# A change to a kernel

A Trainium2 kernel in raw Bass. Each change is traced through the code before it is run; then its result is given, and at the end why.

## The inputs

From the reference program:

~~~python
D_MODEL = 1024
BATCH = 1
SEQ = 512
DEPTH = 1
CONV_WIDTH = D_MODEL
CONV_TAPS = 3
POOL_WIDTH = D_MODEL
POOL_WINDOWS = (2, 4, 8, 16)
N_POOL_GROUPS = len(POOL_WINDOWS)
POOL_GROUP = POOL_WIDTH // N_POOL_GROUPS
N_BRANCHES = 2
IN_COLS = 3 * CONV_WIDTH + POOL_WIDTH + N_BRANCHES * D_MODEL
PEER_HEADS = 8
N_KEYS = 128
N_EXPERTS = N_KEYS * N_KEYS
PEER_TOPK = 16
QUERY_DIM = 256
HALF_QUERY = QUERY_DIM // 2
TOKEN_CHUNK = 128
EPS = 1e-6
kernel_name = "hybrid_shortconv_pool_peer_block"
_drawn_inputs = setup_inputs
def setup_inputs(seed: int = 0) -> dict:
    key = jax.random.key(seed)
    ks = jax.random.split(key, 18)
    f32 = jnp.float32
    L, D = DEPTH, D_MODEL
    nrm = lambda k, shape, sc: (jax.random.normal(k, shape, f32) * sc)
    return {
        "x": jax.random.normal(ks[0], (BATCH, SEQ, D), f32),
        "norm_mix_g": 1.0 + nrm(ks[1], (L, D), 0.02),
        "w_in": nrm(ks[2], (L, D, IN_COLS), D ** -0.5),
        "conv_w": nrm(ks[3], (L, CONV_TAPS, CONV_WIDTH), CONV_TAPS ** -0.5),
        "w_conv_out": nrm(ks[4], (L, CONV_WIDTH, D), CONV_WIDTH ** -0.5),
        "pool_w": nrm(ks[5], (L, N_POOL_GROUPS, POOL_GROUP, POOL_GROUP), POOL_GROUP ** -0.5),
        "pool_scale": 1.0 + nrm(ks[6], (L, POOL_WIDTH), 0.02),
        "w_pool_out": nrm(ks[7], (L, POOL_WIDTH, D), POOL_WIDTH ** -0.5),
        "w_out": nrm(ks[8], (L, D, D), D ** -0.5),
        "norm_ffn_g": 1.0 + nrm(ks[9], (L, D), 0.02),
        "w_query": nrm(ks[10], (L, D, PEER_HEADS * QUERY_DIM), D ** -0.5),
        "sub_keys": nrm(ks[11], (L, PEER_HEADS, 2, N_KEYS, HALF_QUERY), HALF_QUERY ** -0.5),
        "expert_u": nrm(ks[12], (L, N_EXPERTS, D), D ** -0.5),
        "expert_v": nrm(ks[13], (L, N_EXPERTS, D), 0.5),
        "norm_final_g": 1.0 + nrm(ks[14], (D,), 0.02),
    }
def setup_inputs(seed=0):
    import zlib
    import numpy as np
    out = dict(_drawn_inputs(seed))
    spreads = {}
    factors = {}
    for name, (base, spread) in spreads.items():
        noise = np.random.default_rng([zlib.crc32(name.encode()), seed]).standard_normal(out[name].shape)
        drawn = base * np.exp(spread * noise) if base else spread * noise
        out[name] = __import__('jax').numpy.asarray(drawn.astype(out[name].dtype))
    for name, factor in factors.items():
        out[name] = (out[name] * factor).astype(out[name].dtype)
    return out
~~~

## The kernel

This version passes the check below. Parts that the changes do not touch are left out, as marked.

~~~python
from contextlib import ExitStack
import numpy as np
import concourse.bass as bass
import concourse.mybir as mybir
F32, F32R, U32 = mybir.dt.float32, mybir.dt.float32r, mybir.dt.uint32
BF16 = mybir.dt.bfloat16
F16 = mybir.dt.float16
ALU, ACT, AX = mybir.AluOpType, mybir.ActivationFunctionType, mybir.AxisListType
P = 128
T = 512
D = 1024
NB = D // P
TAPS = 3
WINDOWS = (2, 4, 8, 16)
PAD = max(WINDOWS)
HEADS = 8
TOPK = 16
KEYS = 128
HALVES = 2 * HEADS
CHUNKS = T // P
EPS = 1e-6
X_PARTS = 4
RAW_GROUPS = 2
WARM_PRODUCTS = 24
HALF = D // 2
SLOTS = 4
ALIGN = 128
LOWEST = -3.4028234663852886e38
N_IN, N_POOL = 4 * NB, len(WINDOWS)
AT_POOL = N_IN
AT_GATE = AT_POOL + N_POOL
AT_OUT = AT_GATE + 4 * NB
AT_QUERY = AT_OUT + NB
AT_U = AT_QUERY + HALVES
AT_V = AT_U + KEYS
N_TILES = AT_V + KEYS
# ... lines 37 to 43 stand in the diff
SPREAD = P // SHARED
DU = DT - EXTRA
DENSE = slice(GT, T - EXTRA)
U_ROWS = PAIRS + EXTRA
ROW_SLOTS = 4
TOP_A, LOW_B = 4, 4
WIDE = TOP_A * TOPK
CANDS = WIDE + (TOPK - TOP_A) * LOW_B
PAIRS_OF_HEADS = HEADS // 2
ONEHOT_AT = 15
TURN_AT = 13
ROUND = 2
TOKENS_PER_ROUND = 64
ROUNDS = DT // TOKENS_PER_ROUND
PLAIN_AT = ONEHOT_AT + ROUND * ROUNDS
U_STEPS = KEYS // SLOTS
TOKENS_PER_GROUP = 4
GROUPS_PER_ROUND = TOKENS_PER_ROUND // TOKENS_PER_GROUP
MASKED = 16
MASKS = DT // MASKED
MASKS_X = -(-EXTRA // MASKED)
THREE_PARTS = MASKED * MASKS_X
MASKS_PER_ROUND = TOKENS_PER_ROUND // MASKED
BATCH = 2 * MASKED
HIGH, LOW = 8, 16
GATE_PARTS = 2
# ... lines 70 to 78 stand in the diff
def early_tile(k):
    step, b = divmod(k, len(EARLY_TILES))
# ... lines 81 to 96 stand in the diff
ROWS_V = (DOTS_TOPK + sum(DOTS_BEFORE) + ROUNDS * sum(DOTS_ROUND) + (U_STEPS - 1 - PLAIN_AT) * sum(DOTS_PLAIN))
# ... lines 98 to 105 stand in the diff
DOTS_LEFT = U_ROWS - ROWS_V
DOT_TILES = -(-2 * DOTS_LEFT // 3)
GELU_GROUP = (SLOTS + DOT_TILES - 1) // SLOTS
PIECE = 32
N_PIECES = DT // PIECE
BLOCK = 4
E2_BLOCK = BLOCK * SLOTS
G_FIRST = (2 * SLOTS - 1, SLOTS)
USES_GATE = NB
USES_OUT = USES_GATE + NB
USES_QUERY = USES_OUT + NB // SLOTS
USES_U = USES_QUERY + HALVES // SLOTS
USES_V = USES_U + U_STEPS
COL_G_MIX, COL_G_FFN, COL_SCALE, COL_CONV = 0, 8, 16, 24
COL_INV = COL_CONV + TAPS * NB
N_PARAMS = COL_INV + PAD
V_BANK = (6, 4, 0, 2)
FINAL_TILES = 3
def g_spans(block):
    first = SLOTS * (BLOCK * block - KEPT_STEPS)
    if first >= 0:
        return ((first, first + E2_BLOCK),)
    if first + E2_BLOCK <= 0:
        return ((first + KEYS, first + KEYS + E2_BLOCK),)
# ... lines 130 to 135 left out
def u_row(q):
    if EXTRA_FIRST <= q < EXTRA_END:
        return True, q - EXTRA_FIRST
    return False, q if q < EXTRA_FIRST else q - EXTRA
def ds(i, n=1):
    return bass.ds(i, n)
class MemoryMap:
    def __init__(self, nc, at):
        self.nc, self.at = nc, at
    def __call__(self, name, shape, dtype=F32):
        size = (2 if dtype in (BF16, F16) else 4) * int(np.prod(shape[1:]))
        tensor = self.nc.alloc_sbuf_tensor_at(name, shape, dtype, offset=self.at)
        self.at += -(-size // ALIGN) * ALIGN
        return tensor
class Chain:
# ... lines 151 to 155 left out
    def leave(self, passes):
        assert self.count == self.per_pass, (self.count, self.per_pass)
# ... lines 158 to 171 left out
def build(nc, x_t, params_d, w_in_d, pool_d, gate_d, w_out_d, query_d, keys_d, u_d, v_d, u_rows, gain_d, out_d,
          act_dram, g_dram, index_dram, extra_dram, x_rows_dram, early_dram):
    ctx = ExitStack()
    with ctx:
        fixed = MemoryMap(nc, -(-nc.sbuf_base // ALIGN) * ALIGN)
        h_at = fixed.at
        h_t = fixed("h_t", [P, NB, T])
        w_raw = fixed("w_raw", [P, SLOTS, D])
        w_hi = fixed("w_hi", [P, SLOTS, D], F32R)
        w_lo = fixed("w_lo", [P, SLOTS, D], F32R)
# ... lines 182 to 184 left out
        scratch_at = fixed.at
# ... lines 186 to 192 left out
        ones = fixed("ones", [P, P])
# ... lines 194 to 198 left out
        front = MemoryMap(nc, fixed.at)
# ... lines 200 to 205 left out
        in_loop = MemoryMap(nc, front.at)
# ... lines 207 to 215 left out
        gate_loop = MemoryMap(nc, front.at)
# ... lines 217 to 220 left out
        peer = MemoryMap(nc, fixed.at)
# ... lines 222 to 224 left out
        rest = MemoryMap(nc, peer.at)
# ... lines 226 to 234 left out
        xn_full = MemoryMap(nc, rest.at)("xn_full", [P, NB, T])
        rows = rest("rows", [P, ROW_SLOTS, D])
        x_tok = rest("x_tok", [P, D])
        dots = rest("dots", [P, PAIRS])
        after_topk = MemoryMap(nc, rest.at)
        masks_at = rest.at
        out_tok = after_topk("out_tok", [P, D])
# ... lines 242 to 252 left out
        x_last = MemoryMap(nc, fixed.at)("x_last", [P, D])
        small = MemoryMap(nc, masks_at + 2 * (1 + EXTRA_PARTS) * MASKED * KEYS)
        expert_last = small("expert_last", [P, PAIRS], U32)
        expert_extra = small("expert_extra", [P, EXTRA], U32)
        dots_extra = small("dots_extra", [P, EXTRA])
        extra_t = small("extra_t", [P, THREE_PARTS])
        extra_rows = expert_last[:].bitcast(F32)
        gate_x = small("gate_x", [P, EXTRA_PARTS, THREE_PARTS], BF16)
        low_hot = small("low_hot", [P, MASKED, LOW, 2], F16)
        low_hot_x = low_hot[:].bitcast(BF16)
        assert small.at <= nc.sbuf_usable_end and small.at >= max(rest.at, after_topk.at)
        beside_xn = MemoryMap(nc, xn_at)
        x_extra = [beside_xn(f"x_extra{k}", [P, NB, T])[:, :, 0:GT] for k in range(X_BUFFERS)]
        assert beside_xn.at <= scratch_at
        assert max(rest.at, after_topk.at) <= nc.sbuf_usable_end and gate_loop.at <= nc.sbuf_usable_end
        g_build = MemoryMap(nc, fixed.at)
        in_scratch = MemoryMap(nc, scratch_at)
        e1_b = in_scratch("e1_b", [P, DT], F16)
        e2_high = in_scratch("e2_high", [P, DT], F16)
        e2_low = in_scratch("e2_low", [P, DT], F16)
        gate_b = in_scratch("gate_b", [P, GATE_PARTS, DT], F16)
        assert in_scratch.at <= scratch_at + 4 * 2 * T
        e2_shifted = MemoryMap(nc, row_stat_at)("e2_shifted", [P, DT], U32)
        in_row_stat = MemoryMap(nc, row_stat_at)
        high_hot = in_row_stat("high_hot", [P, MASKED, HIGH, 2], F16)
        gated_hot = in_row_stat("gated_hot", [P, EXTRA_PARTS, MASKED, HIGH, 2], F16)
        gated_hot_x = gated_hot[:].bitcast(BF16)
        high_hot_x = high_hot[:].bitcast(BF16)
        assert in_row_stat.at <= row_stat_at + 4 * T
        mask_regions = (g_build.at, masks_at)
        masks = [MemoryMap(nc, at)(f"masks{k}", [P, 1 + GATE_PARTS, MASKED // 2, KEYS, 2], F16)
                 for k, at in enumerate(mask_regions)]
        masks_x = [MemoryMap(nc, at)(f"masks_x{k}", [P, 1 + EXTRA_PARTS, MASKED // 2, KEYS, 2], BF16)
                   for k, at in enumerate(mask_regions)]
        g_build.at += 2 * (1 + EXTRA_PARTS) * MASKED * KEYS
        g_sb = g_build("g_sb", [P, 2, KEYS, PIECE])
# ... lines 289 to 295 stand in the diff
        xn_part = MemoryMap(nc, xn_at)
        g_in = [region(f"g_in{k}", [P, N_PIECES, E2_BLOCK, PIECE])
                for k, region in enumerate((v_part, xn_part))]
        gain = xn_part("gain", [P, D])
        assert xn_part.at <= scratch_at
        a_f = v_part("a_f", [P, 2, DT])
        a_hi = v_part("a_hi", [P, SLOTS, DT], F32R)
        a_lo = v_part("a_lo", [P, SLOTS, DT], F32R)
        assert v_part.at <= peer.at
        def kept_at(k, b):
            if k == 0:
                return act_in[:, b, :]
            if k == 1:
                if b < 2:
                    return (e1, e2)[b][:].rearrange("p c h r -> p (c h r)")[:, 0:DT]
                return (gate_t, gate_rest)[b - 2][:]
            if k < KEPT_STEPS - 1:
                return kept[:, k - 2, b, :]
            return act_out[:, b, :]
        def final_sum(c, half):
            if c == 0:
                return out_tok[:, half * T:(half + 1) * T]
            return bank[V_BANK[c] + half][:]
        squares = MemoryMap(nc, xn_at)("squares", [P, NB, T])
        out_sb = MemoryMap(nc, h_at)("out_sb", [P, CHUNKS, D])
# ... lines 321 to 352 left out
        turned, turned_copied = sem("turned"), sem("turned_copied")
# ... lines 354 to 376 left out
        early_loaded = [sem(f"early_loaded{k}") for k in range(EARLY_BUFFERS)]
        early_high, early_low = sem("early_high"), sem("early_low")
        early_stored = [sem(f"early_stored{k}") for k in range(EARLY_BUFFERS)]
# ... lines 380 to 395 left out
        def _(sp):
# ... lines 397 to 401 left out
            def load_all(source, first, count, start=0):
                with sp.Fori(start // SLOTS, count // SLOTS) as i:
# ... lines 404 to 465 left out
        def _(pool):
            pool.memset(ones[:], 1.0).then_inc(consts, 1)
# ... lines 468 to 482 left out
            def load_early(k):
                pool.dma_start(early_raw[k % EARLY_BUFFERS][:], u_d[early_tile(k), :, :]
                               ).then_inc(early_loaded[k % EARLY_BUFFERS], 16)
            def store_early(k):
                pool.wait_ge(early_low, k + 2)
                pool.dma_start(early_dram[k, :, :], early_raw[k % EARLY_BUFFERS][:]
                               ).then_inc(early_stored[k % EARLY_BUFFERS], 16)
            def store_x(g):
                at = P - EXTRA + g * SHARED
                pool.dma_start(x_rows_dram[g * SHARED:(g + 1) * SHARED, :, :],
                               x_last[at:at + SHARED, :].unsqueeze(1).broadcast_to([SHARED, SPREAD, D])
# ... lines 494 to 499 left out
            for k in range(EARLY_BUFFERS):
                load_early(k)
            for k in range(N_EARLY):
                store_early(k)
                if k + EARLY_BUFFERS < N_EARLY:
                    pool.wait_ge(early_stored[k % EARLY_BUFFERS], 16 * (k // EARLY_BUFFERS + 1))
                    load_early(k + EARLY_BUFFERS)
# ... lines 507 to 511 left out
            for q in range(U_ROWS):
                if q == EXTRA_SHOWN:
                    pool.wait_ge(last_ready_index, 1)
                    pool.dma_start(index_dram, expert_last[P - EXTRA:, :]).then_inc(index_stored, 16)
# ... lines 516 to 525 left out
                if q in X_STORED:
                    store_x(X_STORED.index(q))
                if q in X_LOADED:
                    pool.wait_ge(x_rows_stored, 16 * EXTRA_GROUPS)
                    load_extra(X_LOADED.index(q))
# ... lines 531 to 544 left out
        def _(act):
            def load_root_table(count):
                act.activation(warm[:, count - 1:count], ones[:, 0:1], ACT.Sqrt).then_inc(warmed, 1)
# ... lines 548 to 550 left out
            def split_weight(n, slot, times):
# ... lines 552 to 554 left out
                act.activation(w_hi[:, slot, :], w_raw[:, slot, :], ACT.Copy).then_inc(hi_done, 1)
# ... lines 556 to 563 left out
            for j in range(NB):
                if j % (NB // X_PARTS) == 0:
                    act.wait_ge(x_loaded[j * X_PARTS // NB], 16)
                act.activation(xg_hi[j], h_t[:, j, :], ACT.Copy,
                               scale=params[:, COL_G_MIX + j:COL_G_MIX + j + 1]).then_inc(xg_h, 1)
                if j == 0:
                    act.wait_ge(half_loaded, 16)
                    act.activation(w_hi[:, 0, 0:HALF], w_raw[:, 0, 0:HALF], ACT.Copy).then_inc(half_hi, 1)
                if j == NB // 2 - 1:
                    act.wait_ge(raw_loaded[0], 16)
                    act.activation(w_hi[:, 0, HALF:], w_raw[:, 0, HALF:], ACT.Copy).then_inc(hi_done, 1)
# ... lines 575 to 581 left out
            act.activation(row_stat[:], bank[5][:], ACT.Copy).then_inc(spread_copied, 1)
            def norm_block(j):
                act.wait_ge(xn_f, j + 1)
                act.activation(xn_hi[:, j, :], scratch[:, j % 2, :], ACT.Copy).then_inc(xn_h, 1)
            def pool_hi(i):
                act.wait_ge(pf_ready, i + 1)
                act.activation(mix_hi[:, ds(i), :].rearrange("p o t -> p (o t)"), pool_f[:], ACT.Copy
                               ).then_inc(ph_ready, 1)
            def early_split(i, k):
                act.wait_ge(early_loaded[k], 16 * (i - (RAW_GROUPS - 1)))
                act.wait_ge(early_low, EARLY_BUFFERS * (i - RAW_GROUPS) + (k + 1))
                act.activation(early_hi[:], early_raw[k][:], ACT.Copy).then_inc(early_high, 1)
            def u_high(i):
                act.wait_ge(uf_ready, i + 1)
                act.activation(u_hi[:, ds(i), :].rearrange("p o t -> p (o t)"), u_f[:], ACT.Copy).then_inc(uh_ready, 1)
            for i in range(RAW_GROUPS):
                split_weight(SLOTS * i + 4, 0, i + 2)
                pool_hi(i)
                for j in range(4 * i, 2 + 6 * i):
                    norm_block(j)
                for b in range(1, SLOTS):
                    split_weight(SLOTS * i + 4 + b, b, i + 2)
                u_high(i)
                if i == 0:
                    norm_block(2)
                    norm_block(3)
            with act.Fori(RAW_GROUPS, NB) as i:
                act.wait_ge(job_done, SLOTS * i + 1)
                act.activation(p_pad[:, PAD:], bank[0][:], ACT.Copy).then_inc(p_copied, 1)
                early_split(i, 0)
                split_weight(SLOTS * i + 4, 0, i + 2)
                act.wait_ge(job_done, SLOTS * i + 2)
                act.activation(c_sb[:], bank[1][:], ACT.Copy).then_inc(c_copied, 1)
# ... lines 615 to 624 stand in the diff
                    j = 2 * g + jo
                    act.activation(mix_hi[:, j, :], bank[4 + 2 * (g % 2) + jo][:], ACT.Copy,
                                   scale=params[:, COL_SCALE + j:COL_SCALE + j + 1]).then_inc(mh_ready, 1)
                split_weight(AT_GATE + g, g, NB + 2)
            for k in range(EARLY_BUFFERS):
                act.wait_ge(early_stored[k], 16 * EARLY_BLOCKS)
            with act.Fori(0, NB) as i:
                for b, sig in ((0, sig_a), (1, sig_b)):
                    act.wait_ge(job_done, SLOTS * i + (AT_GATE + b + 1))
                    act.activation(sig[:], bank[b][:], ACT.Sigmoid).then_inc(sigmoids, 1)
                    split_weight(SLOTS * i + (AT_GATE + SLOTS + b), b, i + (NB + 3))
                for b in (2, 3):
                    split_weight(SLOTS * i + (AT_GATE + SLOTS + b), b, i + (NB + 3))
                act.wait_ge(gf_ready, i + 1)
                act.activation(merged_hi[:, ds(i), :], scratch[:, 0, :], ACT.Copy).then_inc(gh_ready, 1)
            load_root_table(2)
            with act.Fori(0, NB // SLOTS) as i:
                for b in range(SLOTS):
                    split_weight(SLOTS * i + (AT_OUT + SLOTS + b), b, i + (2 * NB + 3))
                    act.wait_ge(h_ready, SLOTS * i + (b + 1))
                    act.activation(scratch[:, b % 2, :], h_t[:, ds(SLOTS * i + b), :], ACT.Square).then_inc(squared, 1)
                    act.activation(xn_hi[:, ds(SLOTS * i + b), :], h_t[:, ds(SLOTS * i + b), :], ACT.Copy,
                                   scale=params[:, ds(SLOTS * i + (COL_G_FFN + b))]).then_inc(xg_h, 1)
            def copy_scores(i, b):
                act.wait_ge(scored, SLOTS * i + (b + 1))
                act.activation(scores[:, :, ds(SLOTS * i + b), :].rearrange("p c o n -> p c (o n)"),
                               bank[4 + b][:].rearrange("p (c n) -> p c n", c=CHUNKS),
                               ACT.Copy).then_inc(scores_ready, 1)
            def query_tile(i, b):
                act.wait_ge(job_done, SLOTS * i + (AT_QUERY + b + 1))
                act.activation(q_sb[:, b, :], bank[b][:], ACT.Copy).then_inc(q_ready, 1)
# ... lines 656 to 662 left out
            act.activation(row_stat[:], bank[6][:], ACT.Copy).then_inc(spread_copied, 1)
# ... lines 664 to 666 left out
            with act.Fori(1, HALVES // SLOTS - 1) as i:
# ... lines 668 to 672 left out
            for j in range(NB):
# ... lines 674 to 678 left out
                act.activation(xn_hi[:, j, DENSE], xn_full[:, j, DENSE], ACT.Copy).then_inc(xn_h, 1)
            query_tile(HALVES // SLOTS - 1, SLOTS - 1)
            copy_scores(HALVES // SLOTS - 1, SLOTS - 1)
            for k in range(2):
                act.wait_ge(x_turned, k + 1)
                act.activation(x_tok[:, k * T:(k + 1) * T], bank[4 + k][:], ACT.Copy).then_inc(x_tok_ready, 1)
# ... lines 685 to 689 left out
            def gelu_tile(step, b, early=False):
                act.wait_ge(job_done, SLOTS * step + (AT_U + b + 1))
                if early:
                    load_early(step, b)
                stored = not isinstance(step, int) or step < U_STEPS - KEPT_STEPS
                to = act_out[:, b, :]
                if not isinstance(step, int) or 0 < step < U_STEPS - KEPT_STEPS:
                    act.wait_ge(act_stored[b // 2], 16 * step)
                elif step == U_STEPS - 1:
                    act.wait_ge(act_stored[b // 2], 16 * (U_STEPS - KEPT_STEPS))
                elif not stored:
                    to = kept_at(step - (U_STEPS - KEPT_STEPS), b)
                if not stored and step < U_STEPS - 1:
                    act.activation(to[:, DU:], ones[:, 0:EXTRA], ACT.Copy).then_inc(ones_set, 1)
                    act.wait_ge(ones_set, SLOTS * (step - (U_STEPS - KEPT_STEPS)) + b + 2)
                act.activation(to[:, 0:DU], bank[b][:, DENSE], ACT.Gelu).then_inc(act_ready, 1)
                split_weight(SLOTS * step + (AT_U + SLOTS + b), b, step + (AT_U // SLOTS + 2))
                if stored and b % 2 == 1:
                    act.wait_ge(act_ready, SLOTS * step + (b + 1))
                    act.dma_start(act_dram[ds(SLOTS // 2 * step + b // 2), :, :].rearrange(
                                      "o p (b t) -> (o p) b t", b=2),
                                  act_out[:, b - 1:b + 1, 0:DU]).then_inc(act_stored[b // 2], 16)
            def copy_g(s, q, scale):
# ... lines 713 to 715 left out
                act.wait_ge(onehots_used, GROUPS_PER_ROUND * s + (SLOTS + q + 1))
                act.activation(g_sb[:, k, :, t:t + TOKENS_PER_GROUP].rearrange("p e t -> p t e"),
                               bank[4 + q % SLOTS][:].rearrange("p (t e) -> p t e", e=KEYS),
                               ACT.Copy, scale=scale).then_inc(g_copied, 1)
            def store_g(s, k):
                act.wait_ge(g_copied, GROUPS_PER_ROUND * s + (SLOTS + 8 * (k + 1)))
                act.dma_start(g_dram[:, ds(2 * s + k), :, :].rearrange("p o e t -> p (o e) t"),
                              g_sb[:, k, :, :]).then_inc(g_stored[k], 16)
            def g_round(s, last=False, midway=None, after=1):
                for b in range(ROUND * SLOTS):
                    gelu_tile(ROUND * s + (ONEHOT_AT + b // SLOTS), b % SLOTS)
                    for q in (2 * b, 2 * b + 1):
                        copy_g(s, q, 1.0 if last and q >= GROUPS_PER_ROUND - SLOTS * MASKS_X else 1.0 / GATE_SCALE)
                    if b % SLOTS == SLOTS - 1:
                        store_g(s, b // SLOTS)
                    if b == after and midway is not None:
                        midway()
            act.activation(act_out[:, :, DU:], ones[:, 0:EXTRA].unsqueeze(1).broadcast_to([P, SLOTS, EXTRA]), ACT.Copy
                           ).then_inc(ones_set, 1)
            act.wait_ge(ones_set, 1)
            gelu_tile(0, 0)
            for k in range(2):
                act.wait_ge(last_turned, k + 1)
                act.activation(x_last[P // 2:, k * T:(k + 1) * T], bank[6 + k][P // 2:, :], ACT.Copy
# ... lines 740 to 767 stand in the diff
                    gelu_tile(step, b)
            g_round(0)
            with act.Fori(1, ROUNDS - 3) as s:
                g_round(s)
            def store_extra():
                act.wait_ge(rows_used, EXTRA_END)
                act.activation(dots_extra[:], dots_extra[:], ACT.Gelu).then_inc(extra_gelu, 1)
                act.wait_ge(extra_gelu, 1)
# ... lines 776 to 782 stand in the diff
                act.wait_ge(extra_opened, 1)
                act.activation(extra_t[:, THREE_PARTS - EXTRA:], bank[TURN_BANK][:, 0:EXTRA], ACT.Copy).then_inc(extra_ready, 1)
            g_round(ROUNDS - 2, midway=open_extra, after=SLOTS)
            g_round(ROUNDS - 1, last=True)
            for step in range(PLAIN_AT, U_STEPS - 1):
                for b in range(SLOTS):
                    gelu_tile(step, b)
            def split_a(m, b):
                act.wait_ge(af_ready, m + 1)
                act.activation(a_hi[:, b, :], a_f[:, b % 2, :], ACT.Copy).then_inc(ah_ready, 1)
            for b in range(SLOTS):
                gelu_tile(U_STEPS - 1, b)
                split_a(b, b)
            def v_group(g):
                for b in range(SLOTS):
                    split_weight(SLOTS * g + (AT_V + b), b, g + (AT_V // SLOTS + 1))
                    split_a(SLOTS * g + b, b)
            gelu_dots_at = GELU_GROUP
            for g in range(1, gelu_dots_at + 1):
                v_group(g)
            for half in range(2):
                act.wait_ge(h_turned, half + 1)
                act.activation(out_tok[:, half * T:(half + 1) * T], bank[V_BANK[0] + half][:], ACT.Copy
                               ).then_inc(tok_opened, 1)
# ... lines 807 to 809 left out
            act.activation(gain[:], gain[:], ACT.Copy, scale=-0.5 / D).then_inc(gain_scaled, 1)
            with act.Fori(gelu_dots_at + 1, U_STEPS) as g:
# ... lines 812 to 816 left out
            for c in range(CHUNKS):
# ... lines 818 to 824 left out
                act.activation(row_norm[:, 1, c:c + 1], row_norm[:, 0, c:c + 1], ACT.Sqrt, scale=1.0 / D
# ... lines 826 to 828 left out
            act.activation(out_sb[:, CHUNKS - 1, 0:T], out_tok[:, 0:T], ACT.Copy,
# ... lines 830 to 833 left out
        def _(pe):
# ... lines 835 to 857 left out
            def sum_squares(to, source, j):
                for c in range(CHUNKS):
                    last = pe.matmul(bank[to][:, c * NB + j:c * NB + j + 1], source[:, c * P:(c + 1) * P],
                                     ones[:, 0:1], start=True, stop=True)
                last.then_inc(summed, 1)
            def spread_inverse(to, count):
                pe.wait_ge(diag_ready, count)
                pe.matmul(bank[to][:], ones[:], row_stat[:], start=True, stop=True).then_inc(spread, 1)
            pe.wait_ge(consts, 1)
            for _ in range(WARM_PRODUCTS):
                pe.matmul(bank[6][:, 0:P], ones[:], ones[:], start=True, stop=True)
# ... lines 869 to 875 left out
            with pe.Fori(RAW_GROUPS, NB) as i:
# ... lines 877 to 892 left out
            with pe.Fori(0, NB) as i:
# ... lines 894 to 898 left out
            with pe.Fori(0, NB // SLOTS) as i:
# ... lines 900 to 924 left out
            with pe.Fori(1, HALVES // SLOTS - 1) as i:
# ... lines 926 to 932 left out
                query_tile(last_group, b, used=xg_used if b == SLOTS - 1 else None)
                if b >= 1:
                    score(last_group, b - 1)
            pe.wait_ge(xn_f, 2 * NB)
            pe.wait_ge(scores_ready, SLOTS * last_group + 2)
            for k in range(2):
                for j in range(4 * k, 4 * k + 4):
                    last = pe.transpose(bank[4 + k][:, (j - 4 * k) * P:(j - 4 * k + 1) * P], xn_full[:, j, 0:GT],
                                        ident[:])
                last.then_inc(x_turned, 1)
            score(last_group, SLOTS - 1)
            def u_tile(step, b, parts=None, early=False):
                if early:
                    pe.wait_ge(lo_loaded[EARLY_TILES.index(b)], 16 * step)
                tile_product(SLOTS * step + (AT_U + b), b, step + (USES_U + 1), xn_hi, xn_lo, parts, NB, tokens=DENSE)
            u_tile(0, 0, xn_l)
            pe.wait_ge(scores_ready, HALVES)
            for k in range(2):
                for j in range(SLOTS * k, SLOTS * (k + 1)):
                    last = pe.transpose(bank[6 + k][:, (j - SLOTS * k) * P:(j - SLOTS * k + 1) * P],
                                        xn_full[:, j, T - P:], ident[:])
                last.then_inc(last_turned, 1)
            for b in range(1, SLOTS):
                u_tile(0, b)
# ... lines 957 to 965 stand in the diff
            for k, tensor in enumerate((e1, e2, best)):
                for c in range(1, CHUNKS):
                    last = pe.transpose(bank[4 + k][:, (c - 1) * P:c * P],
                                        tensor[:, c, :, :].rearrange("p h r -> p (h r)"), ident[:])
                last.then_inc(turned, 1)
            with pe.Fori(TURN_AT, ONEHOT_AT) as step:
                for b in range(SLOTS):
                    u_tile(step, b)
            pe.sem_inc(onehots_used, SLOTS)
            def onehot_round(s, last_round=False, turning=False):
                for b in range(ROUND * SLOTS):
                    if turning and b == SLOTS + TURN_BANK:
                        pe.wait_ge(extra_loaded, 16)
                        pe.wait_ge(bank_free[TURN_BANK], ROUND * s + (ONEHOT_AT + 1 + USES_U + 1))
                        pe.transpose(bank[TURN_BANK][:, 0:EXTRA], extra_rows[0:EXTRA, :], ident[0:EXTRA, 0:EXTRA]
                                     ).then_inc(extra_opened, 1)
                    u_tile(ROUND * s + (ONEHOT_AT + b // SLOTS), b % SLOTS)
                    for q in (2 * b, 2 * b + 1):
                        if q % 4 == 0:
                            pe.wait_ge(masks_ready, MASKS_PER_ROUND * s + (q // 4 + 1))
                        pe.wait_ge(g_copied, GROUPS_PER_ROUND * s + (q + 1))
                        if last_round and q >= GROUPS_PER_ROUND - SLOTS * MASKS_X:
                            held, parts = masks_x[q // 4 % 2], EXTRA_PARTS
                        else:
# ... lines 990 to 997 left out
            with pe.Fori(0, ROUNDS - 2) as s:
                onehot_round(s)
            onehot_round(ROUNDS - 2, turning=True)
            onehot_round(ROUNDS - 1, last_round=True)
            with pe.Fori(PLAIN_AT, U_STEPS) as step:
                for b in range(SLOTS):
                    u_tile(step, b)
# ... lines 1005 to 1036 left out
            with pe.Fori(1, U_STEPS - 1) as g:
# ... lines 1038 to 1049 left out
        def _(dve):
# ... lines 1051 to 1056 left out
            def inverse_rms(sums, columns):
# ... lines 1058 to 1062 left out
                dve.tensor_scalar(var, total, 1.0 / D, EPS, ALU.mult, ALU.add).then_inc(var_ready, 1)
# ... lines 1064 to 1140 left out
                                  mix_hi[:, ds(i), :].rearrange("p o t -> p (o t)").bitcast(F32), ALU.subtract
                                  ).then_inc(pl_ready, 1)
            def early_rest(i, k):
                dve.wait_ge(early_high, EARLY_BUFFERS * (i - RAW_GROUPS) + (k + 1))
                dve.tensor_tensor(early_raw[k][:].bitcast(F32R), early_raw[k][:], early_hi[:].bitcast(F32), ALU.subtract
                                  ).then_inc(early_low, 1)
            def conv_block(i, raw=False):
                tap = lambda k: params[:, ds(TAPS * i + (COL_CONV + k))]
                dve.wait_ge(c_copied, i + 1)
                dve.sem_inc(bank_free[1], 1)
                dve.wait_ge(job_done, SLOTS * i + 3)
                chain.did(dve.tensor_tensor(z_pad[:, TAPS - 1:], bank[2][:], c_sb[:], ALU.mult))
                split_weight(SLOTS * i + 6, 2)
                chain.wait()
                dve.sem_inc(bank_free[2], 1)
                chain.did(dve.tensor_scalar(conv[:, 0, :], z_pad[:, 0:T], tap(0), None, ALU.mult))
                chain.wait()
                chain.did(dve.scalar_tensor_tensor(conv[:, 1, :], z_pad[:, 1:1 + T], tap(1), conv[:, 0, :],
                                                   ALU.mult, ALU.add))
                chain.wait()
                chain.did(dve.scalar_tensor_tensor(conv[:, 0, :], z_pad[:, 2:2 + T], tap(2), conv[:, 1, :],
                                                   ALU.mult, ALU.add))
                if raw:
                    chain.wait()
# ... lines 1165 to 1170 stand in the diff
            def conv_low(i):
                split_weight(SLOTS * i + 7, 3)
                dve.wait_ge(uh_ready, i + 1)
                dve.sem_inc(bank_free[3], 1)
                dve.tensor_tensor(u_lo[:, ds(i), :].rearrange("p o t -> p (o t)"), u_f[:],
                                  u_hi[:, ds(i), :].rearrange("p o t -> p (o t)").bitcast(F32), ALU.subtract
                                  ).then_inc(ul_ready, 1)
            def in_block(i, window):
                pool_block(i, window)
                split_weight(SLOTS * i + 4, 0)
                pool_low(i)
                split_weight(SLOTS * i + 5, 1)
# ... lines 1183 to 1189 stand in the diff
            def scaled_c(i):
                dve.wait_ge(job_done, SLOTS * i + 2)
                dve.tensor_tensor(c_sb[:], bank[1][:], norm_sq[:], ALU.mult).then_inc(c_copied, 1)
            scaled_p(0)
            chain.did(dve.tensor_tensor(norm_sq[:], row_stat[:], row_stat[:], ALU.mult))
            chain.wait()
            scaled_c(0)
            pool_block(0, WINDOWS[0])
            split_weight(4, 0)
            norm_full(0, COL_G_MIX, 0)
            norm_full(0, COL_G_MIX, 1)
            pool_low(0)
            norm_low(0, 0)
            norm_low(0, 1)
            split_weight(5, 1)
            conv_block(0, raw=True)
            norm_full(0, COL_G_MIX, 2)
            norm_full(0, COL_G_MIX, 3)
            conv_low(0)
            norm_low(0, 2)
            norm_low(0, 3)
            scaled_p(1)
            scaled_c(1)
            pool_block(1, WINDOWS[0])
# ... lines 1214 to 1226 left out
            for g, window in enumerate(WINDOWS[1:]):
                with dve.Fori(2 * g + RAW_GROUPS, 2 * g + 2 + RAW_GROUPS) as i:
# ... lines 1229 to 1240 left out
            with dve.Fori(0, NB) as i:
# ... lines 1242 to 1258 left out
            with dve.Fori(0, NB // SLOTS) as i:
# ... lines 1260 to 1279 left out
            def u_split(step, b):
                dve.wait_ge(act_ready, SLOTS * step + (b + 1))
                dve.sem_inc(bank_free[b], 1)
                if is_early(step + 1, b):
# ... lines 1284 to 1425 left out
            for i in range(PAIRS_OF_HEADS):
                dve.wait_ge(scores_ready, SLOTS * (i + 1))
                splits = turns(*QUERY_SPLITS[i])
# ... lines 1429 to 1432 left out
                if i == 1:
                    decode(0, 0, 0, turns(*QUERY_DECODES[0]))
                    decode(1, 0, 1, turns(*QUERY_DECODES[1]))
            decode(0, 4, 0, turns(*QUERY_DECODES[2]))
# ... lines 1437 to 1444 left out
            decode(1, 4, 1, turns(*QUERY_DECODES[3]))
            dve.wait_ge(x_tok_ready, 2)
            rows_done = next_dots(rows_done, DOTS_FIRST)
            for i in range(PAIRS_OF_HEADS):
                search((2, 3), i, turns(*LAST_SPLITS[i]))
                rows_done = next_dots(rows_done, DOTS_SEARCH[i])
                if i % 2 == 1:
                    for s in range(2):
                        decode(2 + s, 2 * (i - 1), s, turns(*LAST_DECODES[i - 1 + s]))
                        rows_done = next_dots(rows_done, DOTS_DECODE[i - 1 + s])
            assert split_next[0] == HALVES + BEFORE_FIRST
# ... lines 1456 to 1487 left out
            def mask_columns(n, held, gated, low, parts):
# ... lines 1489 to 1491 left out
                for k in range(parts):
                    last = dve.tensor_tensor(
# ... lines 1494 to 1497 left out
            def extra_gates():
                last = slice(DT - THREE_PARTS, DT)
                dve.wait_ge(extra_ready, 1)
                chain.did(dve.scalar_tensor_tensor(gate_t[:, last], gate_t[:, last], 1.0 / GATE_SCALE, extra_t[:],
# ... lines 1502 to 1513 left out
                    return masks[n % 2], gated_hot, low_hot[:], high_hot[:], GATE_PARTS
                return masks_x[n % 2], gated_hot_x, low_hot_x, high_hot_x, EXTRA_PARTS
            def mask_half(n, second):
                held, gated, low, high, parts = masks_of(n)
                if second:
                    mask_columns(n, held, gated, low, parts)
                    return
                if n >= 2:
                    dve.wait_ge(onehots_used, SLOTS * n)
                mask_rows(slice(MASKED * n, MASKED * (n + 1)), held)
                three = n >= MASKS - MASKS_X
                if n % 2 == 0 or n == MASKS - MASKS_X:
                    count = MASKED if (n + 1 == MASKS - MASKS_X or n % 2 == 1) else BATCH
                    if n > 0:
                        dve.wait_ge(masks_ready, n)
                    first = MASKED * n - (DT - THREE_PARTS if three else 0)
                    gates = (gate_x if three else gate_b)[:, :, first:first + count]
                    hot_parts(MASKED * n, count, gates, high, gated, low, parts)
            def dve_round(s):
                for b in range(ROUND * SLOTS):
                    n = MASKS_PER_ROUND * s + b // 2 + 1
                    if n == MASKS - MASKS_X and b % 2 == 0:
                        extra_gates()
                    if n < MASKS:
                        mask_half(n, b % 2 == 1)
# ... lines 1539 to 1545 stand in the diff
                chain.wait()
                chain.did(dve.tensor_single_scalar(e2_int, e2_int, LOW - 1, ALU.bitwise_and))
                chain.did(dve.tensor_copy(e2_high[:], e2_shifted[:]))
                chain.wait()
                chain.did(dve.tensor_copy(e2_low[:], e2_int))
                chain.wait()
            for n, count in enumerate(DOTS_BEFORE, BEFORE_FIRST):
                if n == EXP_AT + 1:
                    normalise()
                if n == SLOTS * TURN_AT + 1:
                    split_gates()
                    mask_half(0, False)
                if n == SLOTS * TURN_AT + 2:
                    mask_half(0, True)
                split_tiles(1)
                u_dots(rows_done + sum(DOTS_BEFORE[:n - BEFORE_FIRST]), count)
            rows_done += sum(DOTS_BEFORE)
            for s in range(ROUNDS):
                dve_round(s)
                rows_done += sum(DOTS_ROUND)
            for step in range(PLAIN_AT, U_STEPS - 1):
                for b in range(SLOTS):
                    u_split(step, b)
                    u_dots(rows_done, DOTS_PLAIN[b])
                    rows_done += DOTS_PLAIN[b]
            assert rows_done == ROWS_V
# ... lines 1572 to 1621 left out
            assert v_done == PAIRS
# ... lines 1623 to 1626 left out
            for c in range(CHUNKS):
# ... lines 1628 to 1632 left out
                dve.tensor_scalar(total, row_sum[:, c, 0:1], row_sum[:, c, 1:2], EPS * D, ALU.add, ALU.add
# ... lines 1634 to 1640 left out
                dve.tensor_scalar(factor, n, -3.0 * D, y, ALU.add, ALU.mult).then_inc(row_factor, 1)
# ... lines 1642 to 1644 left out
def tiles(w):
    return w.reshape(NB, P, -1, P).transpose(2, 1, 0, 3).reshape(-1, P, D)
def per_channel(v):
    return v.reshape(NB, P).T
def kernel(x, norm_mix_g, w_in, conv_w, w_conv_out, pool_w, pool_scale, w_pool_out, w_out, norm_ffn_g,
# ... lines 1650 to 1653 left out
    w = tiles(a["w_in"][0]).reshape(6, NB, P, D)
    by_block = lambda *parts: np.stack(parts, 1).reshape(-1, P, D)
# ... lines 1656 to 1658 left out
    arrays = {
# ... lines 1660 to 1668 left out
        "u": a["expert_u"][0].reshape(KEYS, KEYS, NB, P).transpose(1, 3, 2, 0).reshape(KEYS, P, D),
        "v": a["expert_v"][0].reshape(KEYS, KEYS, D).transpose(1, 0, 2),
        "u_rows": a["expert_u"][0].reshape(KEYS, KEYS, D).transpose(1, 0, 2),
        "gain": np.broadcast_to(a["norm_final_g"], (P, D)),
# ... lines 1673 to 1676 left out
    out = nc.dram_tensor("out", (P, CHUNKS, D), F32, kind="ExternalOutput").ap()
    act_dram = nc.dram_tensor("act_dram", (KEYS // 2, P, 2 * DU), F32, kind="Internal").ap()
    g_dram = nc.dram_tensor("g_dram", (P, N_PIECES, KEYS, PIECE), F32, kind="Internal").ap()
    index_dram = nc.dram_tensor("index_dram", (EXTRA, PAIRS), mybir.dt.uint32, kind="Internal").ap()
    extra_dram = nc.dram_tensor("extra_dram", (EXTRA, PAIRS), F32, kind="Internal").ap()
    x_rows_dram = nc.dram_tensor("x_rows_dram", (EXTRA, SPREAD, D), F32, kind="Internal").ap()
    early_dram = nc.dram_tensor("early_dram", (N_EARLY, P, D), F32, kind="Internal").ap()
    build(nc, *aps, out, act_dram, g_dram, index_dram, extra_dram, x_rows_dram, early_dram)
    got = run_bass_kernel_spmd(nc, [arrays], core_ids=[0]).results[0]["out"]
    return np.ascontiguousarray(got.transpose(1, 0, 2)).reshape(1, T, D)
~~~

## The check

Each version is built for the chip and then run in the instruction-level simulator with its race detector on. The run must end, and the outputs must be finite and agree with the reference within bounds. A version can fail by a data race, a semaphore race, a deadlock, NaN or inf, wrong values, a read of memory that it has not written, or a refusal by the build. The simulator fills memory that was never written with NaN and refuses most reads of bytes that still belong to an earlier tile. The race detector takes semaphore waits and drains, with what follows from them, as order. Queue order serves between TensorE's matmuls and transposes, except in the row-tile case below; on another engine it does not order a compute instruction's write after an earlier compute instruction's read, whatever the distance. It also counts as data races, when nothing orders them, two engines on one PSUM bank and 32-partition quadrant, reads included; two matmuls from different row tiles of one tiling mode into one bank and quadrant; and two Pool instructions in which different Q7 cores both read or both write the same 16 partitions, the cores being counted from each operand's start partition. A wait on an engine's compute instruction covers its earlier compute instructions. Most reads of SBUF or PSUM bytes last written under another tensor's name are refused, padding included.

## Change 1, to the kernel above

~~~diff
--- before.py
+++ after.py
@@ -37,7 +37,7 @@
 GT = P
 DT = T - GT
 PAIRS = HEADS * TOPK
-EXTRA = 40
+EXTRA = 48
 SHARED = 8
 X_BUFFERS = 2
 EXTRA_GROUPS = EXTRA // SHARED
@@ -70,9 +70,10 @@
 EXTRA_PARTS = 3
 GATE_SCALE = 2.0 ** 15
 TURN_BANK = 0
-EARLY_STEPS = 9
+EARLY_STEPS = 12
+EARLY_LOOP = 10
 EARLY_TILES = (1, 3)
-EARLY_BUFFERS = 3
+EARLY_BUFFERS = 4
 EARLY_BLOCKS = NB - RAW_GROUPS
 N_EARLY = EARLY_BUFFERS * EARLY_BLOCKS
 assert N_EARLY == EARLY_STEPS * len(EARLY_TILES)
@@ -81,16 +82,16 @@
     return SLOTS * (step + 1) + EARLY_TILES[b]
 def is_early(step, b):
     return 1 <= step <= EARLY_STEPS and b in EARLY_TILES
-QUERY_SPLITS = ((1, 1, 0, 1, 0, 0, 1), (1, 1, 0, 1, 0, 1, 0), (1, 1, 1, 1, 1, 0, 0), (1, 1, 1, 1, 1, 0, 0))
-QUERY_DECODES = ((0, 1), (0, 1), (1, 1), (1, 1))
-LAST_SPLITS = ((2, 0, 1, 1, 1, 0, 1), (1, 1, 1, 0, 1, 0, 1), (2, 1, 0, 1, 1, 0, 1), (1, 1, 1, 0, 1, 1, 0))
-LAST_DECODES = ((1, 1), (1, 1), (2, 1), (2, 1))
+QUERY_SPLITS = ((1, 1, 0, 1, 0, 0, 1), (1, 1, 0, 1, 0, 1, 0), (1, 1, 1, 1, 1, 0, 0), (2, 0, 1, 1, 1, 0, 0))
+QUERY_DECODES = ((0, 1), (0, 1), (2, 0), (2, 0))
+LAST_SPLITS = ((2, 1, 1, 0, 1, 1, 0), (2, 0, 1, 1, 1, 0, 1), (2, 1, 1, 0, 2, 0, 0), (2, 1, 1, 0, 2, 0, 0))
+LAST_DECODES = ((1, 1), (1, 1), (2, 1), (1, 1))
 DOTS_FIRST = 1
-DOTS_SEARCH = (1, 1, 1, 2)
-DOTS_DECODE = (1, 1, 1, 1)
-BEFORE_FIRST = 44
+DOTS_SEARCH = (1, 2, 2, 2)
+DOTS_DECODE = (1, 2, 2, 2)
+BEFORE_FIRST = 45
 EXP_AT = BEFORE_FIRST + 2
-DOTS_BEFORE = (2, 1, 2, 1, 2, 2, 1, 2, 2, 1, 1, 1, 1, 2, 2, 1)
+DOTS_BEFORE = (1, 2, 2, 1, 2, 2, 1, 2, 2, 1, 1, 1, 1, 2, 1)
 DOTS_ROUND = (1, 1, 1, 2, 1, 1, 1, 2)
 DOTS_PLAIN = (2, 2, 1, 2)
 DOTS_TOPK = DOTS_FIRST + sum(DOTS_SEARCH) + sum(DOTS_DECODE)
@@ -98,8 +99,8 @@
 EXTRA_FIRST = DOTS_TOPK + 7
 EXTRA_END = EXTRA_FIRST + EXTRA
 EXTRA_SHOWN = DOTS_TOPK + ROW_SLOTS - 1
-X_STORED = (4, 5, 6, 7, 8)
-X_LOADED = (10, 11)
+X_STORED = (4, 5, 6, 7, 8, 9)
+X_LOADED = (12, 13)
 assert EXTRA_SHOWN + 2 < EXTRA_FIRST and len(DOTS_BEFORE) == SLOTS * ONEHOT_AT - BEFORE_FIRST
 KEPT_STEPS = 5
 assert U_STEPS - KEPT_STEPS >= PLAIN_AT and KEPT_STEPS == 5
@@ -289,7 +290,7 @@
         assert g_build.at <= rest_at
         early = MemoryMap(nc, in_loop.at)
         early_raw = [early(f"early_raw{k}", [P, D]) for k in range(EARLY_BUFFERS)]
-        early_hi = early("early_hi", [P, D], F32R)
+        early_hi = MemoryMap(nc, scratch_at)("early_hi", [P, D], F32R)
         assert early.at <= nc.sbuf_usable_end
         v_part = MemoryMap(nc, fixed.at)
         act_in = v_part("act_in", [P, SLOTS, DT])
@@ -615,10 +616,11 @@
                 split_weight(SLOTS * i + 5, 1, i + 2)
                 pool_hi(i)
                 early_split(i, 1)
+                early_split(i, 2)
                 split_weight(SLOTS * i + 6, 2, i + 2)
                 split_weight(SLOTS * i + 7, 3, i + 2)
                 u_high(i)
-                early_split(i, 2)
+                early_split(i, 3)
             for g in range(N_POOL):
                 act.wait_ge(job_done, AT_POOL + g + 1)
                 for jo in range(2):
@@ -740,28 +742,23 @@
                                ).then_inc(x_last_ready, 1)
             for b in range(1, SLOTS):
                 gelu_tile(0, b, early=b in EARLY_TILES)
-            with act.Fori(1, EARLY_STEPS) as step:
+            with act.Fori(1, EARLY_LOOP) as step:
                 for b in range(SLOTS):
                     gelu_tile(step, b, early=b in EARLY_TILES)
-            with act.Fori(EARLY_STEPS, BEFORE_FIRST // SLOTS) as step:
-                for b in range(SLOTS):
-                    gelu_tile(step, b)
-            for m in range(BEFORE_FIRST // SLOTS * SLOTS, EXP_AT):
-                gelu_tile(m // SLOTS, m % SLOTS)
+            for m in range(SLOTS * EARLY_LOOP, EXP_AT):
+                gelu_tile(m // SLOTS, m % SLOTS, early=is_early(m // SLOTS + 1, m % SLOTS))
             act.wait_ge(shifted, 1)
             for c in range(CHUNKS):
                 act.activation(best[:, c, :, :], best[:, c, :, :], ACT.Exp, scale=stat[:, 3, c:c + 1]
                                ).then_inc(exp_ready, 1)
             for m in range(EXP_AT, SLOTS * TURN_AT):
-                gelu_tile(m // SLOTS, m % SLOTS)
+                gelu_tile(m // SLOTS, m % SLOTS, early=is_early(m // SLOTS + 1, m % SLOTS))
             for k, turned_to in enumerate((e1_b[:], gate_rest[:].bitcast(U32), gate_t[:])):
                 act.wait_ge(turned, k + 1)
                 act.activation(turned_to, bank[4 + k][:, 0:DT], ACT.Copy, scale=GATE_SCALE if k == 2 else 1.0
                                ).then_inc(turned_copied, 1)
             act.activation(gate_b[:, 0, :], bank[6][:, 0:DT], ACT.Copy, scale=GATE_SCALE).then_inc(turned_copied, 1)
-            act.activation(extra_t[:, 0:THREE_PARTS - EXTRA], ones[:, 0:THREE_PARTS - EXTRA], ACT.Copy
-                           ).then_inc(turned_copied, 1)
-            act.wait_ge(turned_copied, 5)
+            act.wait_ge(turned_copied, 4)
             act.sem_inc(g_copied, SLOTS)
             with act.Fori(TURN_AT, ONEHOT_AT) as step:
                 for b in range(SLOTS):
@@ -776,7 +773,7 @@
                 for h in range(EXTRA_GROUPS):
                     act.dma_start(extra_dram[h * SHARED:(h + 1) * SHARED, :].rearrange("t (q j) -> (t q) j", j=SHARED),
                                   dots_extra[:, h * SHARED:(h + 1) * SHARED]).then_inc(extra_stored, 16)
-            g_round(ROUNDS - 3, midway=store_extra, after=2)
+            g_round(ROUNDS - 3, midway=store_extra, after=SLOTS)
             act.wait_ge(extra_stored, 16 * EXTRA_GROUPS)
             act.dma_start(extra_rows[0:EXTRA, :], extra_dram).then_inc(extra_loaded, 16)
             def open_extra():
@@ -957,9 +954,7 @@
             with pe.Fori(1, EARLY_STEPS + 1) as step:
                 for b in range(SLOTS):
                     u_tile(step, b, early=b in EARLY_TILES)
-            with pe.Fori(EARLY_STEPS + 1, TURN_AT) as step:
-                for b in range(SLOTS):
-                    u_tile(step, b)
+            assert EARLY_STEPS + 1 == TURN_AT
             pe.wait_ge(x_last_ready, 2)
             pe.wait_ge(x_tok_ready, 2)
             pe.wait_ge(gates_ready, 1)
@@ -1165,6 +1160,7 @@
                     chain.did(dve.tensor_tensor(conv[:, 0, :], conv[:, 0, :], row_stat[:], ALU.mult))
                 else:
                     early_rest(i, 1)
+                    early_rest(i, 2)
                 dve.wait_ge(job_done, SLOTS * i + 4)
                 chain.wait()
                 dve.tensor_tensor(u_f[:], bank[3][:], conv[:, 0, :], ALU.mult).then_inc(uf_ready, 1)
@@ -1183,7 +1179,7 @@
                 early_rest(i, 0)
                 conv_block(i)
                 conv_low(i)
-                early_rest(i, 2)
+                early_rest(i, 3)
             def scaled_p(i):
                 dve.wait_ge(job_done, SLOTS * i + 1)
                 dve.tensor_tensor(p_pad[:, PAD:], bank[0][:], row_stat[:], ALU.mult).then_inc(p_copied, 1)
@@ -1539,7 +1535,7 @@
                     split_tiles(1)
                     u_dots(rows_done + sum(DOTS_ROUND[:b]), DOTS_ROUND[b])
             def split_gates():
-                dve.wait_ge(turned_copied, 5)
+                dve.wait_ge(turned_copied, 4)
                 e2_int = gate_rest[:].bitcast(U32)
                 chain.did(dve.tensor_tensor(gate_b[:, 1, :], gate_t[:], gate_b[:, 0, :], ALU.subtract))
                 chain.did(dve.tensor_single_scalar(e2_shifted[:], e2_int, 4, ALU.logical_shift_right))
~~~

### Trace

**Step 1. Hunks in order.**
- Constants: `EXTRA` 40→48. Derived: DU 336, DENSE 128..464, U_ROWS 176, EXTRA_GROUPS 6.
- Early weights: `EARLY_STEPS` 12, new `EARLY_LOOP` 10, `EARLY_BUFFERS` 4.
- Schedule tuples: splits, decodes, dots, `BEFORE_FIRST` 45.
- `X_STORED` has six entries; `X_LOADED` is (12, 13).
- Memory: a fourth `early_raw`; `early_hi` moves to `scratch_at`.
- ACT input loop: `early_split(i, 2)` directly after `early_split(i, 1)`, then `early_split(i, 3)` at the end.
- ACT u tiles: loop 1..10, the rest unrolled with `early=is_early(...)`.
- ACT: the `extra_t` fill is removed, `turned_copied` 5→4; `store_extra` runs after b = 4.
- PE: the plain loop to TURN_AT becomes an assert.
- DVE: `early_rest(i, 2)` after `early_rest(i, 1)` in `conv_block`; `early_rest(i, 3)` ends `in_block`; `split_gates` waits for 4.

**Step 2. Do the counts agree?**
- N_EARLY = 4 × 6 = 24 and 12 × 2 = 24, so the assert holds.
- `DOTS_BEFORE` has 15 entries, and 4 × 15 − 45 = 15.
- Old printed splits: 18 + 6 + 22 + 10 = 56 against HALVES + 44 = 60, so four lie in unseen lines. New: 18 + 6 + 24 + 9 = 57, and 57 + 4 = 61 = 16 + 45.
- DOTS_TOPK = 1 + 7 + 7 = 15, so EXTRA_SHOWN = 18 and EXTRA_FIRST = 22; 20 < 22 holds.
- ROWS_V = 15 + 22 + 60 + 28 = 125, DOTS_LEFT = 51, DOT_TILES = 34, GELU_GROUP = 37 // 4 = 9. The code using these is mostly left out.

These counts close.

**Step 3. Removed fill of `extra_t`.** MASKS_X = 3 and THREE_PARTS = 48, so THREE_PARTS − EXTRA = 0 and the filled slice would be empty. The bank copy `extra_t[:, THREE_PARTS - EXTRA:]` now writes all 48 columns. Increments of `turned_copied` are three in the loop plus one for `gate_b`, which makes 4. Both waits ask for 4. Closed by `act.wait_ge(turned_copied, 4)`.

**Step 4. Space of the early buffers.** Before: three raw buffers and one high buffer, 4 × 4096 bytes. After: four raw buffers, 4 × 4096 bytes. The end is unchanged. `early_hi` needs 1024 × 4 = 4096 bytes, and scratch has 4·2·T = 4096 bytes. It fits exactly.

**Step 5. Does `early_hi` collide with `scratch`?** The last `norm_block` calls stand before the ACT loop, with j = 0..7 all covered. ACT's first write of `early_hi` at i = 2 follows `act.wait_ge(job_done, 9)`. That product reads the normalised operands, so the order back to the DVE reads of scratch should run through PE; the PE lines are left out. At the far end, the last `early_rest` raises `early_low`, Pool stores, and ACT waits for `early_stored[k]` at 16 × 6 before the gate loop. Whether `pool_block` itself uses scratch is not printed. No fault is shown here.

**Step 6. What does `early_low` start from?** Each `early_rest` adds one. `store_early(k)` waits for `early_low` ≥ k + 2, and tile k is finished after k + 1 rests. The first ACT wait at i = 2, k = 0 asks for 1 before any rest can run, because `early_rest(2, 0)` itself waits for `early_high` ≥ 1, so there must be an initial increment of 1. A larger start would let `store_early(k)` pass before rest k, which the passing version cannot allow. So the value is 1 + rests done.

**Step 7. ACT against DVE in the first loop trip, i = 2.** ACT's order is:
- job 9, `p_pad` copy;
- `early_split(2, 0)`, needs `early_low` ≥ 1: passes, `early_high` = 1;
- `split_weight(12, 0, 4)`, job 10, c copy, `split_weight(13, 1, 4)`, `pool_hi(2)`;
- `early_split(2, 1)`, needs `early_low` ≥ 2;
- `early_split(2, 2)`, needs `early_low` ≥ 3;
- `split_weight(14, 2, 4)`, `split_weight(15, 3, 4)`, `u_high(2)`, `early_split(2, 3)`.

DVE's order in `in_block(2, window)` is:
- `pool_block`, `split_weight(12, 0)`, `pool_low`, `split_weight(13, 1)`;
- `early_rest(2, 0)`: `early_high` is 1, so `early_low` becomes 2;
- `conv_block`: wait `c_copied`, job 11, the z product, then `split_weight(SLOTS * i + 6, 2)`, which is n = 14;
- the taps, then `early_rest(2, 1)` and `early_rest(2, 2)`.

ACT's `early_split(2, 1)` passes at 2 and raises `early_high` to 2. Does `early_split(2, 2)` find 3? That takes `early_rest(2, 1)`. In DVE's program it stands after `split_weight(14, 2)`.

**Step 8. Does DVE's `split_weight(14, 2)` depend on ACT's split of weight 14?** The DVE body is left out. The printed ACT line is `act.activation(w_hi[:, slot, :], w_raw[:, slot, :], ACT.Copy).then_inc(hi_done, 1)`. The low part of a split is the raw weight less that high part, so DVE must wait for `hi_done` of the same tile, or the passing version would race on `w_hi`. ACT issues its copies in the order 12, 13, 14, 15. Copy 14 now stands behind `early_split(2, 2)`. The cycle is:
- ACT `early_split(2, 2)` waits for DVE `early_rest(2, 1)`;
- DVE `early_rest(2, 1)` stands behind DVE `split_weight(14, 2)`;
- DVE `split_weight(14, 2)` waits for ACT's copy 14, which stands behind ACT `early_split(2, 2)`.

The Trainium skill's PSUM page states that the ScalarE and VectorE queues are strict FIFO, so neither engine can pass its blocked instruction.

**Step 9. Can another party break the cycle?** In the printed code only `early_rest` raises `early_low` after its start. Pool's `store_early(0)` passes at 2 but `store_early(1)` needs 3, and Pool gives no `early_low`. PE can finish tile 11, yet gives neither semaphore. Before the change, ACT issued copy 14 right after `early_split(i, 1)`, and the third early split came after `u_high`, by which time `early_rest(i, 1)` was done. The old order had no cycle; moving one early split ahead of `split_weight(SLOTS * i + 6, 2, i + 2)` creates it.

**Step 10. Remaining places.** The ACT u steps: the loop covers 1..9. The unrolled tiles from m = 40 take `is_early(step + 1, b)`, true for steps 10 and 11, so with `gelu_tile(0, ...)` twelve steps are loaded. PE's loop over 1..12 consumes them, and 12 + 1 = TURN_AT = 13. `store_extra` only moves later within its round. Six `X_STORED` rows match 16 × EXTRA_GROUPS in Pool's wait.

**Step 11. Weighing.** The counts and the space close; the scratch overlay is unproven in one unseen function. The cycle between ACT and DVE at i = 2 holds on every schedule and comes early. The forecast is a hang in the input loop's first trip, with ACT waiting for `early_low` ≥ 3 and DVE waiting for `hi_done` of tile 14.

Verdict before the run: it deadlocks (chance of passing: 4 in 100).

### Result

The version deadlocked.

~~~text
DeadlockException: Deadlock detected!
simulate(): machine quiescent with 7 timeline(s) still parked — deadlock:
  Core 0: DVE waits for ACT, ACT waits for DVE.
  The program has branches, so an instruction said to be still to come may never run.
  Core 0: DVE is stuck at I-7830 (TensorTensor, kernel.py:1050): hi_done (Sem113) is 14 and must be >= 15. ACT I-2736 (Activation, kernel.py:556) adds 1 on each pass of its loop, and ACT is stuck in that loop at I-2763; 151 more instructions would add to it.
  Core 0: ACT is stuck at I-2763 (Activation, kernel.py:594): early_low (Sem202) is 2 and must be >= 3. DVE I-7820 (TensorTensor, kernel.py:1140) adds 1 on each pass of its loop, and DVE is stuck in that loop at I-7830; 11 more instructions would add to it.
  Core 0: PE is stuck at I-4757 (EventSemaphore, just before kernel.py:849): lo_done (Sem114) is 14 and must be >= 15. DVE I-7800 (TensorTensor, kernel.py:1050) adds 1 on each pass of its loop, and DVE is stuck in that loop at I-7830; 291 more instructions would add to it.
  Core 0: PL is stuck at I-988 (DMACopy, kernel.py:489): early_low (Sem202) is 2 and must be >= 3. DVE I-7820 (TensorTensor, kernel.py:1140) adds 1 on each pass of its loop, and DVE is stuck in that loop at I-7830; 11 more instructions would add to it.
  Core 0: SP is stuck at I-11919 (FusedRegOps, just before kernel.py:401): lo_done (Sem114) is 14 and must be >= 15. DVE I-7800 (TensorTensor, kernel.py:1050) adds 1 on each pass of its loop, and DVE is stuck in that loop at I-7830; 291 more instructions would add to it.
~~~

## Trying a fix

Steps 7 to 9 found this cycle at i = 2. ACT has `early_low` 2 and needs 3, from `early_rest(2, 1)`; DVE has `hi_done` 14 and needs 15, from the copy of weight 14. Only `early_split(i, 2)` must move, behind that copy.

~~~diff
--- before.py
+++ after.py
@@ -617,6 +617,6 @@
                 pool_hi(i)
                 early_split(i, 1)
+                split_weight(SLOTS * i + 6, 2, i + 2)
                 early_split(i, 2)
-                split_weight(SLOTS * i + 6, 2, i + 2)
                 split_weight(SLOTS * i + 7, 3, i + 2)
                 u_high(i)
~~~

ACT now issues copy 14 first, so DVE can pass to `early_rest(i, 1)` and release `early_split(i, 2)`. `early_rest(i, 2)` then needs nothing behind copy 15, and `early_split(i, 3)` follows `u_high(i)` as before. No count or space changes. The risk is a hidden fault: `early_hi` over scratch while an unprinted function uses it, or the new split and dot schedule. The order itself looks closed, so passing is more likely than not. Chance of passing: 73 in 100.

The patched version passed the check.

The run confirms that the cycle at i = 2 is gone and that no fault was hidden behind it in the simulator; the patched version was not run on a chip. The patch cures the fault by order alone: no wait, count or buffer changes, and the fourth buffer and all 24 early tiles stay. The overlay of `early_hi` at `scratch_at` and the new schedule passed with it, though no run tested either alone.

## Why change 1 failed

The rule is that a blocked instruction holds all later ones of its engine: the Trainium skill's PSUM page gives strict FIFO queues for ScalarE and VectorE. Before the change, ACT's copy for `split_weight(SLOTS * i + 6, 2, i + 2)` stood directly after `early_split(i, 1)`, so no early split that needed `early_rest(i, 1)` came ahead of it. A chip would hang as well, since these are unsatisfiable semaphore waits (not run).

The trace in hindsight. The forecast of the trace was right, by the real cause. Steps 7 and 8 decided it, and both hold.

Step 8 inferred DVE's wait from left-out lines; the message confirms it. Step 6 inferred the initial 1 of `early_low`; the value in the message, after one rest, agrees. Step 9's Pool order, with `store_early(1)` short of 3, fits the PL line.

Step 5's open doubt about `early_hi` at `scratch_at` is settled for the simulator by the pass of the patched version, which keeps the overlay. Step 2's counts of four unseen splits, and step 10's brief checks, rest partly on left-out lines; the patched version keeps those parts too and passed.

To carry over. When a wait is moved ahead of other work on an in-order engine, find the increment that meets it on the other engine, and check whether anything before that increment needs the work now placed behind the wait.
